# A change to a kernel

A Trainium2 kernel in Tile. Each change is traced through the code before it is run; then its result is given, and at the end why.

## The inputs

From the reference program:

~~~python
D_MODEL = 1024
BATCH = 1
SEQ = 2048
DEPTH = 1
D_MIX = D_MODEL
ATT_HEADS = 8
HEAD_DIM = 64
D_ATT = ATT_HEADS * HEAD_DIM
D_CONV = D_MIX - D_ATT
DILATED_PATTERNS = ((128, 1), (512, 4), (2048, 16))
ROPE_THETA = 500000.0
ROT_DIM = HEAD_DIM // 4
CONV_WIDTH = 31
N_MEM = 256
XATT_HEADS = 4
XATT_HEAD_DIM = D_MODEL // XATT_HEADS
D_FF = 4 * D_MODEL
D_IN = 3 * D_ATT + 2 * D_CONV
EPS = 1e-6
NEG_INF = -1e30
kernel_name = "hybrid_dilated_swa_conformer_encoder"
_drawn_inputs = setup_inputs
def setup_inputs(seed: int = 0) -> dict:
    key = jax.random.key(seed)
    ks = jax.random.split(key, 20)
    f32 = jnp.float32
    def w(k, shape, fan_in):
        return jax.random.normal(k, shape, f32) * (fan_in ** -0.5)
    def gain(k, shape):
        return 1.0 + 0.02 * jax.random.normal(k, shape, f32)
    return {
        "x": jax.random.normal(ks[0], (BATCH, SEQ, D_MODEL), f32),
        "mem": jax.random.normal(ks[1], (BATCH, N_MEM, D_MODEL), f32),
        "norm_mix_g": gain(ks[2], (DEPTH, D_MODEL)),
        "w_in": w(ks[3], (DEPTH, D_MODEL, D_IN), D_MODEL),
        "conv_w": w(ks[4], (DEPTH, CONV_WIDTH, D_CONV), CONV_WIDTH),
        "conv_b": 0.02 * jax.random.normal(ks[5], (DEPTH, D_CONV), f32),
        "conv_ln_g": gain(ks[6], (DEPTH, D_CONV)),
        "conv_ln_b": 0.02 * jax.random.normal(ks[7], (DEPTH, D_CONV), f32),
        "w_out": w(ks[8], (DEPTH, D_MIX, D_MODEL), D_MIX),
        "norm_x_g": gain(ks[9], (DEPTH, D_MODEL)),
        "norm_mem_g": gain(ks[10], (DEPTH, D_MODEL)),
        "w_xq": w(ks[11], (DEPTH, D_MODEL, D_MODEL), D_MODEL),
        "w_xk": w(ks[12], (DEPTH, D_MODEL, D_MODEL), D_MODEL),
        "w_xv": w(ks[13], (DEPTH, D_MODEL, D_MODEL), D_MODEL),
        "w_xo": w(ks[14], (DEPTH, D_MODEL, D_MODEL), D_MODEL),
        "norm_mlp_g": gain(ks[15], (DEPTH, D_MODEL)),
        "w_up": w(ks[16], (DEPTH, D_MODEL, D_FF), D_MODEL),
        "w_down": w(ks[17], (DEPTH, D_FF, D_MODEL), D_FF),
        "norm_final_g": gain(ks[18], (D_MODEL,)),
    }
def setup_inputs(seed=0):
    import zlib
    import numpy as np
    out = dict(_drawn_inputs(seed))
    spreads = {}
    factors = {'norm_mix_g': 5.658,
     'conv_b': 3.518,
     'conv_ln_g': 5.356,
     'conv_ln_b': 6.51,
     'norm_x_g': 8.0,
     'norm_mem_g': 8.0,
     'norm_mlp_g': 9.89,
     'norm_final_g': 8.463}
    for name, (base, spread) in spreads.items():
        noise = np.random.default_rng([zlib.crc32(name.encode()), seed]).standard_normal(out[name].shape)
        drawn = base * np.exp(spread * noise) if base else spread * noise
        out[name] = __import__('jax').numpy.asarray(drawn.astype(out[name].dtype))
    for name, factor in factors.items():
        out[name] = (out[name] * factor).astype(out[name].dtype)
    return out
~~~

## The kernel

This version passes the check below. Parts that the changes do not touch are left out, as marked.

~~~python
import math
from contextlib import ExitStack
from itertools import chain, islice
import numpy as np
import concourse.bass as bass
from concourse import mybir
from concourse.masks import make_identity
F32 = mybir.dt.float32
F32R = mybir.dt.float32r
F16 = mybir.dt.float16
BF16 = mybir.dt.bfloat16
I32 = mybir.dt.int32
AF = mybir.ActivationFunctionType
ALU = mybir.AluOpType
AX = mybir.AxisListType
PSUM = bass.MemoryType.PSUM
DRAM = bass.MemoryType.DRAM
P = 128
S = 2048
D = 1024
H = 8
HD = 64
DATT = 512
# ... lines 24 to 30 left out
KC = D // P
NG = S // 512
PADI = 16
ROW = 66
VW = 130
VR = 8 * VW
GV = {"mix": 0, "x": 8, "mlp": 16, "final": 24, "conv_b": 32, "ln_g": 36, "ln_b": 40}
def f(ap):
    return ap.bitcast(F32)
def hybrid_layer(ctx, tc, A, out):
    nc = tc.nc
    ACT, DVE, POOL, PE = nc.scalar, nc.vector, nc.gpsimd, nc.tensor
    def pool(name, space=None, stack=ctx, side="left"):
        kw = {"reuse_waits": "tile", "side": side} if space is None else {"space": space}
        return stack.enter_context(tc.tile_pool(name=name, bufs=1, **kw))
    def dma(o, i, q=None):
        (q or nc.sync).dma_start(o, i)
    dr = pool("dram", DRAM)
    top = pool("top", side="right")
    cst = pool("cst")
# ... lines 51 to 53 left out
    def ps(kind, name, shape=(P, 512), dtype=F32):
        if isinstance(banks[kind], str):
            kind = banks[kind]
        n = turn.get(kind, 0)
        turn[kind] = n + 1
        return psp.tile(list(shape), dtype, tag=f"bank{banks[kind][n % len(banks[kind])]}", name=name)
    last = {}
    def after(stack, *names):
        for nm in names:
            if nm in last:
                stack.enter_context(tc.issue_after(last[nm].ins))
    def pinned(gen, *names):
        while True:
            with ExitStack() as st:
                after(st, *names)
                if next(gen, st) is st:
                    return
            yield
    def weave(main, *sides):
        due = [0.0] * len(sides)
        for _ in main:
            for i, (side, rate) in enumerate(sides):
                due[i] += rate
                while due[i] >= 1:
                    due[i] -= 1
                    next(side, None)
    def drain(*gens):
# ... lines 81 to 89 stand in the diff
    cscr = [dr.tile([P, S], F32, name=f"cscr{c}") for c in range(4)]
    oscr = [[dr.tile([S, 2 * ROW], F32, name=f"oscr{p}_{q}") for q in (1, 2)] for p in range(4)]
    cath = [dr.tile([P, S], F32R, name=f"cath{k}") for k in range(KC)]
    catl = [dr.tile([P, S], F32R, name=f"catl{k}") for k in range(KC)]
    ascr = dr.tile([XH // 2, P, KC, 2, NMEM], F32, name="ascr")
    bscr = dr.tile([KC, P, KC, P], F32, name="bscr")
    BLK = ("b11", "b21", "b22", "t1", "t2", "t3", "t4")
    rscr = {(b, k): dr.tile([P, 512], F32, name=f"r{b}_{k}") for b in BLK for k in range(DFF // 256)}
    hscr = {(p, k): dr.tile([P, 512], F32, name=f"hs{p}_{k}") for p in (2, 3) for k in range(KC)}
    loscr = {(w, i): dr.tile([P, KC * P], F32R, name=f"lo{w}{i}") for w in "ud" for i in range(DFF // P)}
    ident = cst.tile([P, P], F32, name="ident")
    make_identity(nc, ident)
    ones = cst.tile([P, 4], F32, name="ones")
    DVE.memset(ones, 1.0)
    zero = cst.tile([P, 64], F32, name="zero")
    DVE.memset(zero, 0.0)
    mhalf = cst.tile([P, 1], F32, name="mhalf")
    DVE.memset(mhalf, -0.5)
    gv = cst.tile([P, 64], F32, name="gv")
    gm = cst.tile([P, 8], F32, name="gm")
    vinv = cst.tile([P, 4], F32, name="vinv")
    vmul = cst.tile([P, 4], F32, name="vmul")
    cw = cst.tile([P, 4, 32], F32, name="cw")
    rmem = cst.tile([P, 4], F32, name="rmem")
# ... lines 114 to 120 stand in the diff
        mvec = t2("mvec", F32, (8, P))
        dma(mvec, A["norm_mem_g"][0].rearrange("(k p) -> k p", p=P))
        pm = ps("c", "pmvec")
        PE.transpose(pm[:, 0:8], mvec, ident[0:8, 0:8])
        ACT.copy(gm, pm[:, 0:8])
    def setup():
        vecs, cwn = t2("vecs", F32, (64, P)), t2("cwn", F32, (32, DCONV))
        DVE.memset(vecs, 0.0)
        DVE.memset(cwn, 0.0)
        for nm, key in (("norm_mix_g", "mix"), ("norm_x_g", "x"), ("norm_mlp_g", "mlp"),
                        ("conv_b", "conv_b"), ("conv_ln_g", "ln_g"), ("conv_ln_b", "ln_b")):
            v = A[nm][0].rearrange("(k p) -> k p", p=P)
            dma(vecs[GV[key]:GV[key] + v.shape[0], :], v)
        dma(vecs[GV["final"]:GV["final"] + 8, :], A["norm_final_g"].rearrange("(k p) -> k p", p=P))
        dma(cwn[0:CW, :], A["conv_w"][0])
        pv = ps("c", "pvec")
        PE.transpose(pv[:, 0:64], vecs, ident[0:64, 0:64])
        for c in range(4):
            PE.transpose(pv[:, 64 + 32 * c:96 + 32 * c], cwn[:, c * P:(c + 1) * P], ident[0:32, 0:32])
# ... lines 140 to 142 left out
        top_ = t2("gtop", F32, (P, 8))
        DVE.tensor_tensor(gmix, g8, g8, op=ALU.mult)
        DVE.tensor_reduce(top_[:, 0:1], gmix, axis=AX.X, op=ALU.max)
        pg = ps("c", "pgain")
        bcast_rows(pg, top_[:, 0:1], 1)
        DVE.tensor_reduce(top_[:, 1:2], pg[:, 0:P], axis=AX.X, op=ALU.max)
        DVE.tensor_scalar(top_[:, 2:3], top_[:, 1:2], 2.0 ** -20, 1e-30, op0=ALU.mult, op1=ALU.max)
        pow2_below(top_[:, 4:5], top_[:, 2:3], top_[:, 3:4])
        DVE.reciprocal(back[:, 0:1], top_[:, 4:5])
        for i, x in enumerate((0.5, -0.125, 1024.0)):
            DVE.tensor_scalar(back[:, 1 + i:2 + i], back[:, 0:1], x, None, op0=ALU.mult)
        DVE.tensor_scalar(gmix, g8, top_[:, 4:5], None, op0=ALU.mult)
    def pow2_below(dst, v, t):
        POOL.tensor_tensor(t, v, mhalf, op=ALU.pow)
        DVE.tensor_scalar(dst.bitcast(I32), t.bitcast(I32), 0x7F800000, None, op0=ALU.bitwise_and)
    kept_scale = {}
    def wscale(raw, key, factor):
        if key not in kept_scale:
# ... lines 161 to 170 stand in the diff
            DVE.reciprocal(v[:, 3:4], c)
            DVE.tensor_scalar(e, v[:, 3:4], back[:, factor:factor + 1], None, op0=ALU.mult)
            kept_scale[key] = c, e
            yield
        else:
            yield
            yield
    def scaled_split(raw, c, hi, lo, eng):
        ACT.activation(raw, raw, AF.Copy, scale=c)
        ACT.copy(hi, raw)
        eng.tensor_tensor(lo, raw, hi, op=ALU.subtract)
    def wlin(kind, name):
        return lp.tile([P, 8, P], F32 if kind == "raw" else F16, tag="l" + kind, name=f"l{kind}_{name}",
                       bufs=3 if kind == "raw" else 2)
    def gain(key, k):
        if key == "mem":
            return gm[:, k:k + 1]
        c = GV[key] + k
        return gv[:, c:c + 1]
    def rstd_col(dst, ss_ps, n, stat):
        v = stat.tile([P, 8], F32, tag="st_v", name="st_v", bufs=2)
        t = stat.tile([P, 8], F32, tag="st_t", name="st_t", bufs=2)
        DVE.tensor_scalar(v[:, :n], ss_ps, 1.0 / D, EPS, op0=ALU.mult, op1=ALU.add)
        newton_rsqrt(dst, v[:, :n], t[:, :n])
    def newton_rsqrt(dst, v, t):
        POOL.tensor_tensor(dst, v, mhalf.to_broadcast([P, v.shape[1]]), op=ALU.pow)
        DVE.tensor_tensor(t, dst, dst, op=ALU.mult)
        DVE.scalar_tensor_tensor(t, t, -0.5, v, op0=ALU.mult, op1=ALU.mult)
        DVE.scalar_tensor_tensor(dst, t, 1.5, dst, op0=ALU.add, op1=ALU.mult)
    def bcast_rows(dst_ps, col, n):
        for j in range(n):
            PE.transpose(dst_ps[:, j * P:(j + 1) * P], col[:, j:j + 1].to_broadcast([P, P]), ident)
    def wsplit2(wp, raw, name, bufs=2, shape=(P, 8, P), lo_eng=None):
# ... lines 204 to 206 left out
        (lo_eng or DVE).tensor_tensor(lo, raw, f(hi), op=ALU.subtract)
# ... lines 208 to 212 left out
        PE.matmul(o, lh, rh, start=first, stop=False)
        PE.matmul(o, lh, rl, start=False, stop=False)
        last["pe"] = PE.matmul(o, ll, rh, start=False, stop=end)
    w_in, w_out = A["w_in"][0], A["w_out"][0]
# ... lines 217 to 222 left out
    def conv_unit(c, n, alloc, u):
        acc = alloc("acc", (P, 512), f"cacc{c}_{n}")
# ... lines 225 to 231 left out
    def conv_ln(n, alloc):
# ... lines 233 to 238 left out
        sm = alloc("sum", F32, f"lsum{n}")
        q = alloc("q", F32, f"lq{n}")
        col = [alloc(f"col{i}", F32, f"lcol{n}{i}", (P, 4)) for i in range(3)]
        def colsum(key):
            pc = ps("c", f"lps{n}{key}")
# ... lines 244 to 246 left out
        DVE.tensor_tensor(sm, cs[0], cs[1], op=ALU.add)
        DVE.tensor_tensor(sm, sm, cs[2], op=ALU.add)
        DVE.tensor_tensor(sm, sm, cs[3], op=ALU.add)
# ... lines 250 to 264 left out
        DVE.tensor_scalar(col[1], colsum("v"), 1.0 / DCONV, EPS, op0=ALU.mult, op1=ALU.add)
# ... lines 266 to 268 left out
        rb2 = ps("c", f"lrc{n}")
# ... lines 270 to 275 left out
        for c in range(4):
# ... lines 277 to 279 left out
            POOL.tensor_tensor(tl_, cs[c], f(th_), op=ALU.subtract)
# ... lines 281 to 283 left out
    early = ExitStack()
    wp = pool("weights")
    xna = {n: pool(f"x{n}", stack=lin) for n in (2, 3)}
    lp = pool("lin", stack=lin)
    small = lp.tile([P, P], F32, name="small")
    DVE.memset(small, 2.0 ** -30)
    xna.update({n: pool(f"x{n}", stack=early, side="right") for n in (0, 1)})
    XH_ = {}
    XL_ = {}
    def xpool(part, i, n, name):
        return xna[n].tile([P, 2, 512], F16, tag=f"x{part}{i}", name=name)
    def xtiles(n):
        for i in range(KC // 2):
# ... lines 297 to 306 stand in the diff
    def sumsq(sp, t, ss, j, n):
        for e in range(2):
            q = sp.tile([P, 512], BF16, tag="junk", name="junk", bufs=1)
            ACT.activation(q, t[e], AF.Square, accum_out=ss[:, n * e + j:n * e + j + 1])
    def rstd_nat(sp, nat, name):
        n = len(nat)
        ss = sp.tile([P, 8], F32, tag="ss", name=f"ss{name}", bufs=2)
        for j in range(n):
            sumsq(sp, nat[j], ss, j, n)
        r = sp.tile([P, 4], F32, tag="rs", name=f"rs{name}", bufs=2)
        DVE.tensor_tensor(ss[:, 0:n], ss[:, 0:n], ss[:, n:2 * n], op=ALU.add)
        rstd_col(r[:, 0:n], ss[:, 0:n], n, sp)
# ... lines 319 to 325 stand in the diff
        rbs = sp.tile([P, 512], F32, tag="rbs", name=f"rbs{n}", bufs=1)
        ACT.copy(rbs, rb)
        yield
        for k in range(KC):
            pt = ps("a", f"xt{n}_{k}")
            for j in range(4):
                PE.transpose(pt[:, j * P:(j + 1) * P], nat_cols(nat[j], k), ident)
            xt = sp.tile([P, 512], F32, tag="xt", name=f"xts{n}_{k}", bufs=3)
            DVE.tensor_copy(xt, pt)
            dma(xscr[k][:, 512 * n:512 * (n + 1)], xt)
            xv = sp.tile([P, 512], F32, tag="xv", name=f"xv{n}_{k}", bufs=2)
            DVE.scalar_tensor_tensor(xv, pt, gmix[:, k:k + 1], rbs, op0=ALU.mult, op1=ALU.mult)
            ACT.copy(XH_[k, n], xv)
            POOL.tensor_tensor(XL_[k, n], xv, XH_[k, n], op=ALU.subtract)
            yield
    def t2(name, dtype=F32, shape=(P, 512)):
        return lp.tile(list(shape), dtype, tag="t2", name=name, bufs=8)
    def memory(sp, mp):
        def mpool(part, i, n, name, shape, dtype=F32R):
            return mp.tile(list(shape), dtype, tag=f"m{n}{part}{i}", name=name)
        nat = [load_nat(sp, A["mem"][0, P * j:P * (j + 1), :], f"mn{j}") for j in range(2)]
        mh, ml = ([mpool(q, i, 3, f"m{q}{i}", (P, 4, NMEM)) for i in range(2)] for q in "hl")
        for k2 in range(KC // 2):
            pt = ps("b", f"mt{k2}")
            for e in range(2):
                for j in range(2):
                    PE.transpose(pt[:, e * 256 + j * P:e * 256 + (j + 1) * P],
                                 nat_cols(nat[j], 2 * k2 + e), ident)
            for e in range(2):
                k = 2 * k2 + e
                hv, lv = mh[k // 4][:, k % 4, :], ml[k // 4][:, k % 4, :]
                src = pt[:, e * 256:(e + 1) * 256]
                ACT.activation(hv, src, AF.Copy, scale=gain("mem", k))
# ... lines 359 to 372 left out
                raw = wp.tile(list(shape), F32, tag="raw", name=f"mraw_{name}", bufs=2)
# ... lines 374 to 378 left out
        def split(src, name, shape=(P, 8, P)):
# ... lines 380 to 440 left out
        for h in range(XH):
# ... lines 442 to 445 left out
            for mc in range(2):
                for nh in range(2):
# ... lines 448 to 454 left out
                    ev = t2(f"eb{h}{mc}{nh}")
# ... lines 456 to 459 left out
    def run(gens, steps):
        live = list(zip(gens, steps))
        while live:
            for g in list(live):
                for _ in range(g[1]):
                    if next(g[0], live) is live:
                        live.remove(g)
                        break
    def linear(wh, wl, n):
        pt = ps("mm", "lin")
        drain(linear_steps(pt, wh, wl, n))
        return pt
    def linear_steps(pt, wh, wl, n):
        for k in range(KC):
            mm3(pt, wh[:, k, :], wl[:, k, :], XH_[k, n], XL_[k, n], k == 0, k == KC - 1)
            if k < KC - 1:
                yield
    def pipeline(*units):
        stage = {}
        def to(i, n):
            while i < len(units) and stage.get(i, 0) < n:
                stage[i] = stage.get(i, 0) + 1
                next(units[i], None)
        to(0, 4)
        to(1, 3)
# ... lines 485 to 495 stand in the diff
            raw = wlin("raw", f"{x}{c}{ns[0]}")
            dma(raw, wcols(w_in, c0))
            yield
            yield from wscale(raw, f"{x}{c}", 1 if x == "g" else 0)
            sc, e = kept_scale[f"{x}{c}"]
            if x == "a" and not fine:
                DVE.tensor_scalar(cwu[:, c], cw[:, c], e, None, op0=ALU.mult)
            wh, wl = wlin("whi", f"{x}{c}{ns[0]}"), wlin("wlo", f"{x}{c}{ns[0]}")
            scaled_split(raw, sc, wh, wl, POOL)
            yield
            for n in ns:
                pt = ps("mm", "lin")
                for _ in linear_steps(pt, wh, wl, n):
                    if fine:
                        yield
                if x == "g":
                    sig[n] = t2(f"sig{c}_{n}")
                    ACT.activation(sig[n], pt, AF.Tanh, scale=e)
                else:
                    u = t2(f"u{c}_{n}")
                    last["dve"] = DVE.scalar_tensor_tensor(u, sig[n], 1.0, pt, op0=ALU.add, op1=ALU.mult)
                    dma(uscr[c][:, 15 + 512 * n:15 + 512 * (n + 1)], u)
                yield
        return unit("g", 3 * DATT + DCONV + c * P), unit("a", 3 * DATT + c * P)
    def vscale():
        for pr in range(4):
            sq = [t2(f"vsq{pr}{q}", F32, (P, 4, P)) for q in range(2)]
            for q in range(2):
                dma(sq[q], wcols(w_in, 2 * DATT + P * pr, rows=(4 * q, 4 * q + 4)))
            for q in range(2):
                ACT.activation(sq[q], sq[q], AF.Square)
            POOL.tensor_tensor(sq[0], sq[0], sq[1], op=ALU.add)
# ... lines 528 to 530 left out
            with ExitStack() as st:
                after(st, "pe", "dve")
                pc = ps("c", f"vss{pr}")
# ... lines 534 to 544 left out
    def lin_v():
        wh, wl = (lbv.tile([P, 8, 512], F16, tag=f"wv{q}", name=f"wv{q}") for q in "hl")
        raws = {}
        def load(e):
            raws[e] = wp.tile([P, 8, P], F32, tag="raw", name=f"raw_v{e}", bufs=2)
            dma(raws[e], wcols(w_in, 2 * DATT + P * e))
        def split(e):
            with ExitStack() as st:
                after(st, "pe")
                pc = ps("c", f"vbc{e}")
                bcast_rows(pc, vmul[:, e:e + 1], 1)
            DVE.tensor_tensor(raws[e], raws[e], pc[:, 0:P].unsqueeze(1).to_broadcast([P, KC, P]), op=ALU.mult)
            es = slice(e * P, (e + 1) * P)
            ACT.copy(wh[:, :, es], raws[e])
            POOL.tensor_tensor(wl[:, :, es], raws[e], wh[:, :, es], op=ALU.subtract)
        load(0)
        load(1)
        yield
        split(0)
        split(1)
        load(2)
        load(3)
        yield
        yield
        split(2)
        split(3)
        yield
        for t in range(4 * NG):
            n, j = divmod(t, 4)
            pt = ps("mm", f"v_{t}")
            for k in range(KC):
                sl = slice(j * P, (j + 1) * P)
                mm3(pt, XH_[k, n][:, sl], XL_[k, n][:, sl], wh[:, k, :], wl[:, k, :], k == 0, k == KC - 1)
            st = lbv.tile([P, 8, VW], F16, tag="vst", name=f"vst_{t}", bufs=4)
            POOL.memset(st[:, :, HD:HD + 2], 1.0)
            p3 = pt.rearrange("p (h d) -> p h d", d=HD)
            ACT.activation(st[:, :, 0:HD], p3, AF.Copy, scale=2.0 ** -10)
            last["dve"] = DVE.scalar_tensor_tensor(st[:, :, HD + 2:VW], p3, 2.0 ** -10, st[:, :, 0:HD], op0=ALU.mult,
                                                   op1=ALU.subtract)
# ... lines 584 to 589 stand in the diff
            h, d = divmod(c * P + p, 48)
            m = min(48 - d, P - p)
            o.append((p, h, 16 + d, m))
            p += m
        return o
    def lin_qk(isq, c):
        base = 0 if isq else DATT
        nm = f"{'q' if isq else 'k'}{c}"
        v = w_in.rearrange("(k p) m -> p k m", p=P)
        raw = wlin("raw", nm)
        if c == "r":
            for k in range(KC):
# ... lines 602 to 608 stand in the diff
            for x in range(2):
                rv = raw.rearrange("p k (h x j) -> p k h x j", x=2, j=8)[:, :, :, x, :]
                hv = hi[:, :, x * 64:(x + 1) * 64].rearrange("p k (j h) -> p k h j", h=H)
                lv = lo[:, :, x * 64:(x + 1) * 64].rearrange("p k (j h) -> p k h j", h=H)
                ACT.copy(hv, rv)
                DVE.tensor_tensor(lv, rv, hv, op=ALU.subtract)
        else:
# ... lines 616 to 622 stand in the diff
        def rope(n):
            t = []
            for i in range(2 if c == "r" else 0):
                t.append(t2(f"rope{i}_{nm}{n}"))
                dma(t[i], A["rope"][i, :, 512 * n:512 * (n + 1)])
            return t
        nxt = rope(0)
        yield
# ... lines 631 to 649 stand in the diff
            pt = linear(hi, lo, n)
            if c == "r":
                ct, sn = rc
                sw = t2(f"sw_{nm}{n}")
                ACT.copy(sw[0:64], pt[64:128])
                ACT.copy(sw[64:128], pt[0:64])
                last["dve"] = DVE.tensor_tensor(ct, pt, ct, op=ALU.mult)
                POOL.tensor_tensor(sn, sw, sn, op=ALU.mult)
                POOL.tensor_tensor(ct, ct, sn, op=ALU.add)
                src = ct
            else:
                src = pt
# ... lines 662 to 679 stand in the diff
                          None if z else nc.scalar)
            yield
    def ln_tiles(pl):
        def alloc(role, dtype, name, shape=(P, 512)):
            if role[:3] == "col":
                return pl.tile(list(shape), F32, tag="cl_" + role, name=name)
            if role[:2] == "cs":
                return pl.tile(list(shape), F32, tag="u" if role[2] < "2" else "acc", name=name, bufs=2)
            return pl.tile(list(shape), dtype, tag="vr", name=name, bufs=2)
        return alloc
    def conv_units(pl, n, cs=(0, 1, 2, 3), ahead=True):
        def alloc(role, shape, name):
            return pl.tile(list(shape), F32, tag=role, name=name, bufs=2)
        u = conv_load(cs[0], n, alloc)
        yield
        yield
        for i, c in enumerate(cs):
            nxt = conv_load(cs[i + 1], n, alloc) if ahead and i + 1 < len(cs) else None
            yield from conv_unit(c, n, alloc, u)
            u = nxt or (conv_load(cs[i + 1], n, alloc) if i + 1 < len(cs) else None)
    def conv(pl, n):
        yield from pinned(conv_units(pl, n), "dve")
        yield from conv_ln(n, ln_tiles(pl))
    def both(*gens):
        for _ in zip(*gens):
            yield
        drain(*gens)
    def edges():
        zrow = wp.tile([16, 1, VR], F16, tag="raw", name="zrow", bufs=2)
        DVE.memset(zrow, 0.0)
        zb = zrow.to_broadcast([16, 16, VR])
        for t0 in (0, 256 + S):
            dma(vtok[t0:t0 + 256].rearrange("(q x) e -> q x e", q=16), zb)
        for c in range(4):
            dma(uscr[c][:, 0:15], zero[:, 0:15])
            dma(uscr[c][:, 15 + S:2080], zero[:, 0:17])
    with ExitStack() as st:
        sp = pool("stage", stack=st)
        setup0()
        mp = pool("mem", stack=st)
        mg = memory(sp, mp)
        next(mg)
        next(mg)
        setup()
# ... lines 724 to 753 stand in the diff
    kq = pool("att_keys", stack=attn, side="right")
    aq = pool("att_q", stack=attn, side="right")
    mask = pool("mask", stack=attn, side="right").tile([P, 6 * 256 + P], F32, name="mask")
    dma(mask, A["masks"])
    wk = pool("att_work", stack=attn, side="right")
    wk.tile([P, 144], F32, name="wpad")
    def att_probs(pat, m, so, dst, mn):
        nk = dst.shape[1]
        last["dve"] = DVE.tensor_tensor_reduce(dst, so, mask[:, 256 * m:256 * m + nk], 1.0, 3e38, ALU.add, ALU.min, mn)
        last["act"] = ACT.activation(dst, dst, AF.Exp, bias=mn, scale=-1.0)
    def att_turn(sm):
        pt = ps("T", "pt", (P, 4, P))
        for j in range(4):
            last["pe"] = PE.transpose(pt[:, j, :], sm[:, j, :], ident)
        ph = wk.tile([P, 4, P], F16, tag="ph", name="ph", bufs=3)
        pl = wk.tile([P, 4, P], F16, tag="pl", name="pl", bufs=3)
        ACT.copy(ph, pt)
        DVE.tensor_tensor(pl, pt, ph, op=ALU.subtract)
        return ph, pl
    def att_pv(o, th_, tl_, vv, first, end):
        PE.matmul(o, th_, vv[:, 0:HD + 1], start=first, stop=False)
# ... lines 775 to 813 stand in the diff
        o8 = {}
        def unit(rq, qh, ql):
            if rq % 2 == 0:
                o8[0] = p2_.tile([P, 8, ROW], F32, tag="o3", name=f"o3_{h}{rq}", bufs=2)
# ... lines 818 to 835 stand in the diff
            opt = ps("O", "opt3", (P, 4, HD + 1))
            for z in range(4):
                att_pv(opt[:, z], ph[:, z], pl[:, z], vt[2][:, 4 * rq + z, hh * VW:(hh + 1) * VW], True, True)
            if rq % 2:
                ACT.copy(os_[:, :, 0:HD + 1], opt)
            else:
                DVE.tensor_copy(os_[:, :, 0:HD + 1], opt)
            if rq % 2:
                dma(oscr[pr][1].rearrange("(p r) (h e) -> p r h e", r=16, h=2)[:, 4 * rq - 4:4 * rq + 4, hh], o2,
                    nc.gpsimd)
        for rq in range(4):
            if rq == 0:
                q[1] = far_q(h, 1)
            yield unit(rq, *(x[:, 512 * (rq % 2):512 * (rq % 2) + 512] for x in q[rq // 2]))
            if rq == 2 and h < H - 1:
                q[0] = far_q(h + 1, 0)
    cats = {}
    def combine(p, pr, o0):
# ... lines 854 to 864 left out
        sm_ = top.tile([P, 5, 8], F32, tag="csm", name=f"csm{p}{pr}")
        e3 = top.tile([P, 3, 4, 2], F32, tag="ce", name=f"ce{p}{pr}")
# ... lines 867 to 895 left out
        for i in range(3):
            src = ld[:, i - 1, :, :, 0:HD] if i else o0[:, :, :, 0:HD]
# ... lines 898 to 902 left out
        ct = [cats[0][x, pr] if end else aq.tile([P, 512], F32R, tag=f"ct{x}", name=f"ct{x}{p}{pr}") for x in "hl"]
# ... lines 904 to 914 left out
    def att_units(p, far, then):
# ... lines 916 to 921 left out
        def load_v(pr, pats):
# ... lines 923 to 931 left out
            if 1 in pats:
                vt[1] = aq.tile([P, 4, 2, 2 * VW], F16, tag="v2", name=f"v2_{p}{pr}")
                for c in range(2):
                    src = vtok[512 * (p + c):512 * (p + c) + 512, es].rearrange("(i a b) e -> b a i e", a=4, b=4)
                    for b in range(4):
                        dma(vt[1][:, b, c], src[b])
        def unit(pr, hh, pat, g, k, q_, opt, o0):
            if pat and not g and not hh:
                o1[0] = (far if far and pr % 2 == 0 else aq).tile([P, 4, 2, ROW], F32, tag="o1", name=f"o1_{p}{pr}")
            os_ = o1[0] if pat else o0
            sp_ = ps("S", "s")
            sm = wk.tile([P, 4, P], F32, tag="sm", name="sm", bufs=3)
            probs = []
            for z in range(2):
                blk = 2 * g + z
                if pat == 0:
                    qs = slice(P * blk, P * blk + P)
                    kv = k[:, :, 8 * blk + 12:8 * blk + 28].rearrange("p r (c i) -> p c r i", c=2)
                    m = 0 if 4 * p + blk == 0 else (2 if 4 * p + blk == 15 else 1)
                else:
                    qs = slice(P * blk, P * blk + P) if not far else slice(blk, 512, 4)
                    kv = k[:, blk:16:4, 0:64].rearrange("p r (c i) -> p c r i", c=2)
# ... lines 954 to 962 left out
            ph, pl = att_turn(sm)
# ... lines 964 to 1009 left out
    def att(p, far=None):
        comb = iter(())
        def then(pr, o0):
            nonlocal comb
            drain(comb)
# ... lines 1015 to 1017 left out
        for u in chain(att_units(p, far, then), (None, None)):
            if u:
                next(u)
            yield
            if a:
                next(a)
            if b:
                next(b, None)
            next(comb, None)
            yield
            a, b = u, a
        for _ in comb:
            yield
    turn_w = [0]
    def wpost(src, name, shape=(P, 8, P)):
        raw = wp.tile(list(shape), F32, tag="raw", name=f"raw_{name}", bufs=2)
        dma(raw, src)
        n = turn_w[0]
        turn_w[0] += 1
        return wsplit2(wq if n % 4 > 1 else wp, raw, name, shape=shape)
    wout = {}
    def ahead(m):
        raw = wp.tile([P, 8, P], F32, tag="raw", name=f"raw_o0{m}", bufs=2)
        dma(raw, wcols(w_out, m * P))
        yield
        yield
        yield
        wout[m] = wsplit2(wp, raw, f"o0{m}")
        turn_w[0] += 1
        yield
    banks.update(mm=(0, 1), S=(3, 4), T=(5, 6), O=(7, 2), c="T")
# ... lines 1049 to 1055 stand in the diff
        for _ in range(38):
            next(rest)
        c01 = []
        def ln_alloc(role, dtype, name, shape=(P, 512)):
            if role[:3] == "col":
                return top.tile(list(shape), F32, tag="cl_" + role, name=name)
            if role in ("cs0", "cs1"):
                if not c01:
                    c01.append(aq.tile([P, 2, 512], F32, tag="ld", name="lc01"))
                return c01[0][:, int(role[2])]
            if role in ("cs2", "cs3", "sum"):
                return aq.tile(list(shape), F32, tag={"cs2": "cth", "cs3": "ctl", "sum": "cat"}[role], name=name)
            return t2(name, dtype)
        ln0 = pinned(conv_ln(0, ln_alloc), "pe")
        first = pinned(att(0, p2_), "pe")
        weave(islice(first, 50), (ln0, 0.33), (rest, 0.75))
        drain(ln0)
        weave(islice(first, 74), (rest, 0.75))
        drain(rest)
    lin.close()
    banks.update(mm=(0, 1, 2), O=(7,))
    wq_st = ExitStack()
    wq = pool("w_post", stack=wq_st, side="right")
    zp = pool("post_z")
    dense = ExitStack()
    xp_ = pool("post_x", stack=dense)
    yp = pool("post_y", stack=dense)
    pp = pool("post", stack=dense)
    conv_st = ExitStack()
    cv = pool("conv", stack=conv_st)
    def tmp(name, bufs=4, dtype=F32, shape=(P, 512)):
        return pp.tile(list(shape), dtype, tag="tmp", name=name, bufs=bufs)
# ... lines 1088 to 1100 left out
    def rstd_from(ssum):
        pc = ps("c", "nps")
# ... lines 1103 to 1117 left out
        for q, src in (("h", cath), ("l", catl)):
# ... lines 1119 to 1121 left out
    def resid_linear(load, rhs, korder, resid, hs, ssum, key, y, name, steps=False, done=None):
# ... lines 1123 to 1145 left out
        return {(q, k): ytile(q, k, f"{name}{q}{p}_{k}") for k in range(KC) for q in "hl"}
# ... lines 1147 to 1210 left out
    def wmlp(p, src, w, i, shape):
# ... lines 1212 to 1216 left out
        raw = wp.tile(list(shape), F32, tag="raw", name=f"raw_{w}1_{i}", bufs=2)
# ... lines 1218 to 1220 left out
        pl = wq if n % 4 > 1 else wp
# ... lines 1222 to 1285 left out
    class Chain:
# ... lines 1287 to 1289 left out
        def steps(self, make):
# ... lines 1291 to 1302 left out
    drain(first)
# ... lines 1304 to 1326 left out
    Y = {}
    def block(pl, b):
        Y[b] = {q: [pl.tile([P, 512], F32R, tag=f"{b}{q}{k}", name=f"Y{b}{q}{k}") for k in range(4)] for q in "hl"}
# ... lines 1330 to 1341 left out
    def swap_late():
# ... lines 1343 to 1345 left out
        for k in range(KC):
            yn2.append(yb2.tile([P, 512], F32, tag=f"{('t1', 't4')[k // 4]}l{k % 4}", name=f"yn2_{k}"))
            b = Y["b21" if k > 3 else "b11"]
            POOL.tensor_tensor(yn2[k], f(b["h"][k % 4]), f(b["l"][k % 4]), op=ALU.add)
    drain(before_mlp(3, h3, swap_late))
# ... lines 1351 to 1361 left out
    def late_tile(b, k):
        t = Y.setdefault(b, {"h": [], "l": []})
        for q in "hl":
            t[q].append(ybl[0].tile([P, 512], F32R, tag=f"{b}{q}{k}", name=f"Y{b}{q}{k}"))
# ... lines 1366 to 1372 left out
        DVE.tensor_tensor(t1b, n[0], yn2[k], op=ALU.subtract)
        DVE.tensor_tensor(t2b, n[1], t1b, op=ALU.subtract)
# ... lines 1375 to 1378 left out
        DVE.tensor_tensor(t3b, n[1], n[0], op=ALU.subtract)
# ... lines 1380 to 1391 left out
    def wpair(pl, t, name, shape=(P, 8, P)):
        return wsplit2(pl, t, name, shape=shape)
    def wraw(src, name):
        raw = wp.tile([P, 8, P], F32, tag="raw", name=f"raw_{name}", bufs=2)
# ... lines 1396 to 1442 left out
        DVE.tensor_tensor(u2, b2, c1, op=ALU.add)
# ... lines 1444 to 1448 left out
        DVE.tensor_tensor(u3, b2, c1, op=ALU.add)
        if not done:
            prod(b3, a5, "t1", True)
        DVE.tensor_tensor(r22, b3, u3, op=ALU.add)
        r21 = u3
        DVE.tensor_tensor(r21, b4, u3, op=ALU.add)
# ... lines 1455 to 1483 left out
    banks.update(X=(0, 1, 2, 3), Y=(4, 5, 6, 7), c=(4, 5, 6, 7))
# ... lines 1485 to 1496 left out
    def wsplits(name, srcs):
        n = turn_w[0]
        turn_w[0] += 1
        pl = wq if n % 4 > 1 else wp
# ... lines 1501 to 1506 left out
    def sweep(tag, blocks, weights, kinds):
        acc = []
# ... lines 1509 to 1527 left out
        raw = wp.tile([P, 2, 512], F32, tag="raw", name=f"raw_da{k}", bufs=2)
# ... lines 1529 to 1532 left out
        raw = wd_.tile([P, 512], F32, tag="araw", name=f"raw_db{k}", bufs=4)
        dma(raw, w_rows(k + NP, 1))
        DVE.tensor_tensor(keep[k], raw, keep[k], op=ALU.subtract)
        return [raw, keep[k]]
    def w_third(k):
        raw = wd_.tile([P, 2, 512], F32, tag="araw", name=f"raw_dc{k}", bufs=4)
# ... lines 1539 to 1543 left out
        DVE.tensor_tensor(keep[k], r12, keep[k], op=ALU.subtract)
        return [r12, raw[:, 0]]
    def plus(dst, src, eng):
        eng.tensor_tensor(dst, dst, src, op=ALU.add)
    def join(out, a, b):
        DVE.tensor_tensor(out, a, b, op=ALU.add)
# ... lines 1550 to 1587 left out
        yield from rows_out(p, [fin[p, m] for m in range(KC)], r,
                            lambda c, g: op_.tile([P, 512], F32, tag="o", name=f"ot{p}{c}{g}", bufs=4), "c")
# ... lines 1590 to 1592 left out
    drain(rows(2))
# ... lines 1594 to 1600 left out
    drain(rows(3))
def _constants():
# ... lines 1603 to 1609 left out
    t2 = (4 * (32 * c - 16 + i) + a).reshape(-1)[None, :]
# ... lines 1611 to 1620 left out
    sg = np.where(np.arange(P) < 64, -1.0, 1.0).astype(np.float32)[:, None]
    rope = np.stack([cos[j], sg * sin[j]]).astype(np.float32)
    return {"masks": np.ascontiguousarray(masks), "rope": np.ascontiguousarray(rope)}
_INS = ['x', 'mem', 'norm_mix_g', 'w_in', 'conv_w', 'conv_b', 'conv_ln_g', 'conv_ln_b', 'w_out', 'norm_x_g',
        'norm_mem_g', 'w_xq', 'w_xk', 'w_xv', 'w_xo', 'norm_mlp_g', 'w_up', 'w_down', 'norm_final_g']
_OUTS = [((1, 2048, 1024), 'float32')]
def kernel(**inputs):
# ... lines 1628 to 1634 left out
    src = {n: inputs[n] for n in _INS}
# ... lines 1636 to 1641 left out
    for i, (shape, dtype) in enumerate(_OUTS):
        dt = _mybir.dt.from_np(_np.dtype(dtype))
        outs.append(nc.dram_tensor(f"out_{i}_dram", shape, dt, kind="ExternalOutput").ap())
# ... lines 1645 to 1649 left out
~~~

## The check

Each version is built for the chip and then run in the instruction-level simulator with its race detector on. The run must end, and the outputs must be finite and agree with the reference within bounds. A version can fail by a data race, a semaphore race, a deadlock, NaN or inf, wrong values, a read of memory that it has not written, or a refusal by the build. The simulator fills memory that was never written with NaN and refuses most reads of bytes that still belong to an earlier tile. Tile gives a tile its slot at its first write; tiles of one tag take their slots in the order in which the code first writes them, while other ready work may be reordered; a deadlock over slots is found when the kernel is built. The race detector takes semaphore waits and drains, with what follows from them, as order. Queue order serves between TensorE's matmuls and transposes, except in the row-tile case below; on another engine it does not order a compute instruction's write after an earlier compute instruction's read, whatever the distance. It also counts as data races, when nothing orders them, two engines on one PSUM bank and 32-partition quadrant, reads included; two matmuls from different row tiles of one tiling mode into one bank and quadrant; and two Pool instructions in which different Q7 cores both read or both write the same 16 partitions, the cores being counted from each operand's start partition. A wait on an engine's compute instruction covers its earlier compute instructions. Most reads of SBUF or PSUM bytes last written under another tensor's name are refused, padding included.

## Change 1, to the kernel above

~~~diff
--- before.py
+++ after.py
@@ -81,9 +81,9 @@
         for g in gens:
             for _ in g:
                 pass
-    kscr = dr.tile([2, HD, H, 16, 160], F32R, name="kscr")
-    qscr = dr.tile([2, HD, H, S], F32R, name="qscr")
-    qfar = dr.tile([2, HD, H, 16, P], F32R, name="qfar")
+    kscr = dr.tile([2, HD, H, 16, 160], F16, name="kscr")
+    qscr = dr.tile([2, HD, H, S], F16, name="qscr")
+    qfar = dr.tile([2, HD, H, 16, P], F16, name="qfar")
     vtok = dr.tile([256 + S + 256, VR], F16, name="vtok")
     uscr = [dr.tile([P, 2080], F32, name=f"uscr{c}") for c in range(4)]
     xscr = [dr.tile([P, S], F32, name=f"xscr{k}") for k in range(KC)]
@@ -114,7 +114,7 @@
     cst.tile([P, 48], F32, name="cpad")
     cwu = cst.tile([P, 4, 32], F32, name="cwu")
     gmix = cst.tile([P, 8], F32, name="gmix")
-    back = cst.tile([P, 4], F32, name="back")
+    back = cst.tile([P, 8], F32, name="back")
     wscl = cst.tile([P, 32], F32, name="wscl")
     lin = ExitStack()
     def setup0():
@@ -161,10 +161,14 @@
             i = 2 * len(kept_scale)
             junk = lp.tile([P, 8, P], BF16, tag="sqj", name=f"sqj_{key}")
             v = lp.tile([P, 4], F32, tag="sqv", name=f"sqv_{key}", bufs=2)
-            ACT.activation(junk, raw, AF.Square, accum_out=v[:, 0:1])
-            yield
-            pc = ps("c", f"sqs_{key}")
-            PE.matmul(pc[:, 0:1], small, v[:, 0:1], start=True, stop=True)
+            with ExitStack() as st:
+                after(st, "pe")
+                ACT.activation(junk, raw, AF.Square, accum_out=v[:, 0:1])
+            yield
+            with ExitStack() as st:
+                after(st, "pe")
+                pc = ps("c", f"sqs_{key}")
+                PE.matmul(pc[:, 0:1], small, v[:, 0:1], start=True, stop=True)
             DVE.tensor_scalar(v[:, 1:2], pc[:, 0:1], 1e-30, None, op0=ALU.max)
             c, e = wscl[:, i:i + 1], wscl[:, i + 1:i + 2]
             pow2_below(c, v[:, 1:2], v[:, 2:3])
@@ -297,10 +301,10 @@
             for part, dst in (("h", XH_), ("l", XL_)):
                 t = xpool(part, i, n, f"x{part}{i}_{n}")
                 dst[2 * i, n], dst[2 * i + 1, n] = t[:, 0], t[:, 1]
-    def load_nat(sp, src, name, bufs=10):
+    def load_nat(sp, src, name, bufs=10, q=None):
         t = [sp.tile([P, 512], F32, tag="nat", name=f"{name}_{e}", bufs=bufs) for e in range(2)]
         for e in range(2):
-            dma(t[e], src[:, 512 * e:512 * e + 512])
+            dma(t[e], src[:, 512 * e:512 * e + 512], q)
         return t
     def nat_cols(t, k):
         return t[k // 4][:, (k % 4) * P:(k % 4 + 1) * P]
@@ -319,7 +323,7 @@
         return r
     def xprep(sp, n):
         xtiles(n)
-        nat = [load_nat(sp, A["x"][0, 512 * n + P * j:512 * n + P * (j + 1), :], f"xn{n}_{j}") for j in range(4)]
+        nat = [load_nat(sp, A["x"][0, 512 * n + P * j:512 * n + P * (j + 1), :], f"xn{n}_{j}", q=nc.gpsimd if n else None) for j in range(4)]
         r = rstd_nat(sp, nat, f"x{n}")
         rb = ps("c", f"rb{n}")
         bcast_rows(rb, r, 4)
@@ -485,11 +489,11 @@
         to(2, 1)
         for i, u in enumerate(units):
             to(i + 1, 4)
-            to(i + 2, 2)
             to(i + 3, 1)
             for _ in u:
                 yield
-                to(i + 2, 3)
+                to(i + 2, 2)
+            to(i + 2, 3)
     def glu(c, ns, fine=False):
         sig = {}
         def unit(x, c0):
@@ -584,6 +588,32 @@
             dma(vtok[256 + P * t:256 + P * (t + 1)], st.rearrange("p h e -> p (h e)"))
             if t % 2:
                 yield
+    def qkscale():
+        acc = top.tile([P, 16], F32, tag="qka", name="qka")
+        for k in range(KC):
+            for x in range(2):
+                t = t2(f"qks{k}{x}")
+                dma(t, w_in[P * k:P * k + P, DATT * x:DATT * x + DATT])
+                with ExitStack() as st:
+                    after(st, "pe")
+                    ACT.activation(t, t, AF.Square, accum_out=acc[:, 8 * x + k:8 * x + k + 1])
+            yield
+        v = top.tile([P, 4], F32, tag="qkv", name="qkv")
+        DVE.tensor_reduce(v[:, 0:2], acc.rearrange("p (x k) -> p x k", x=2), axis=AX.X, op=ALU.add)
+        yield
+        with ExitStack() as st:
+            after(st, "pe")
+            pc = ps("c", "qkp")
+            PE.matmul(pc[:, 0:2], small, v[:, 0:2], start=True, stop=True)
+        DVE.tensor_scalar(v[:, 0:2], pc[:, 0:2], 1e-30, None, op0=ALU.max)
+        DVE.reciprocal(v[:, 2:3], v[:, 1:2])
+        DVE.tensor_tensor(v[:, 2:3], v[:, 2:3], v[:, 0:1], op=ALU.mult)
+        DVE.tensor_scalar(v[:, 2:3], v[:, 2:3], 2.0 ** -60, 2.0 ** 60, op0=ALU.max, op1=ALU.min)
+        pow2_below(v[:, 3:4], v[:, 2:3], v[:, 1:2])
+        DVE.tensor_scalar(back[:, 2:3], back[:, 2:3], v[:, 3:4], None, op0=ALU.mult)
+        DVE.reciprocal(v[:, 0:1], v[:, 3:4])
+        DVE.tensor_scalar(back[:, 4:5], back[:, 0:1], v[:, 0:1], None, op0=ALU.mult)
+        yield
     def segs(c):
         o, p = [], 0
         while p < P:
@@ -602,7 +632,7 @@
                 dma(raw[:, k, :].rearrange("p (h j) -> p h j", j=16),
                     v[:, k, base:base + DATT].rearrange("p (h d) -> p h d", d=HD)[:, :, 0:16])
             yield
-            yield from wscale(raw, nm, 2 if isq else 0)
+            yield from wscale(raw, nm, 2 if isq else 4)
             sc, e = kept_scale[nm]
             hi, lo = wlin("whi", nm), wlin("wlo", nm)
             ACT.activation(raw, raw, AF.Copy, scale=sc)
@@ -616,7 +646,7 @@
             for p, h, d, m in segs(c):
                 dma(raw[:, :, p:p + m], v[:, :, base + h * HD + d:base + h * HD + d + m])
             yield
-            yield from wscale(raw, nm, 2 if isq else 0)
+            yield from wscale(raw, nm, 2 if isq else 4)
             sc, e = kept_scale[nm]
             hi, lo = wlin("whi", nm), wlin("wlo", nm)
             scaled_split(raw, sc, hi, lo, POOL)
@@ -631,19 +661,19 @@
         def store(d, t, tail, q=None):
             if c != "r":
                 for p, h, d0, m in segs(c):
-                    dma(f(d[(slice(d0, d0 + m), h) + tail]), f(t[p:p + m]), q)
+                    dma(d[(slice(d0, d0 + m), h) + tail], t[p:p + m], q)
             else:
                 v = d[(slice(0, 16), slice(0, H)) + tail]
-                dma(f(v.rearrange("d h s -> (d h) s" if len(tail) == 1 else "d h r i -> (d h) r i")), f(t), q)
+                dma(v.rearrange("d h s -> (d h) s" if len(tail) == 1 else "d h r i -> (d h) r i"), t, q)
         w = 64 if isq else 80
         for n in range(NG):
             hf = n // 2
             i0 = 0 if isq or hf else PADI
             if n % 2 == 0:
-                far = [lbk.tile([P, 16, 80], F32R, tag=f"st{x}", name=f"st{x}_{nm}{hf}", bufs=2)[:, :, 0:w] for x in "hl"]
+                far = [lbk.tile([P, 16, 80], F16, tag=f"st{x}", name=f"st{x}_{nm}{hf}", bufs=2)[:, :, 0:w] for x in "hl"]
                 if not isq:
                     for t in far:
-                        POOL.memset(f(t[:, :, 64:] if hf else t[:, :, 0:PADI]), 0.0)
+                        POOL.memset(t[:, :, 64:] if hf else t[:, :, 0:PADI], 0.0)
             rc = nxt
             if n + 1 < NG:
                 nxt = rope(n + 1)
@@ -662,18 +692,18 @@
             sl = slice(i0 + 32 * (n % 2), i0 + 32 * (n % 2) + 32)
             fh, fl = (t[:, :, sl].rearrange("p r i -> p i r") for t in far)
             if isq:
-                o = t2(f"qh_{nm}{n}", F32R)
-                l = lbk.tile([P, 512], F32R, tag="ql", name=f"ql_{nm}{n}", bufs=3)
+                o = lbk.tile([P, 512], F16, tag="qo", name=f"qo_{nm}{n}", bufs=3)
+                l = lbk.tile([P, 512], F16, tag="ql", name=f"ql_{nm}{n}", bufs=3)
                 ACT.activation(o, src, AF.Copy, scale=e)
-                last["dve"] = DVE.scalar_tensor_tensor(l, src, e, f(o), op0=ALU.mult, op1=ALU.subtract)
+                last["dve"] = DVE.scalar_tensor_tensor(l, src, e, o, op0=ALU.mult, op1=ALU.subtract)
                 cols = (slice(512 * n, 512 * (n + 1)),)
                 for z, (t, ft) in enumerate(((o, fh), (l, fl))):
                     store(qscr[z], t, cols, None if z else nc.scalar)
-                    POOL.tensor_copy(f(ft), f(t).rearrange("p (i r) -> p i r", r=16))
+                    POOL.tensor_copy(ft, t.rearrange("p (i r) -> p i r", r=16))
             else:
                 s3 = src.rearrange("p (i r) -> p i r", r=16)
                 ACT.activation(fh, s3, AF.Copy, scale=e)
-                last["dve"] = DVE.scalar_tensor_tensor(fl, s3, e, f(fh), op0=ALU.mult, op1=ALU.subtract)
+                last["dve"] = DVE.scalar_tensor_tensor(fl, s3, e, fh, op0=ALU.mult, op1=ALU.subtract)
             if n % 2:
                 for z, t in enumerate(far):
                     store((qfar if isq else kscr)[z], t, (slice(0, 16), slice(w * hf, w * hf + w)),
@@ -724,30 +754,23 @@
         run([mg, chain(xprep(sp, 0), xprep(sp, 1))], (3, 1))
         banks["mm"] = (0, 1, 2, 5, 6)
         early01 = (0, 1)
-        units = list(chain(glu(0, early01), glu(1, early01)))
+        units = [u for c in range(4) for u in glu(c, early01)]
         units += [lin_qk(isq, c) for c in ("r", 0, 1, 2) for isq in (False, True)]
-        steps = pipeline(*units, *glu(2, early01), *glu(3, early01), lin_v())
+        steps = pipeline(*units, lin_v())
         next(steps)
         later = chain(xprep(sp, 2), xprep(sp, 3))
-        weave(islice(steps, 7), (later, 2.5))
-        drain(later)
+        qks = qkscale()
+        weave(islice(steps, 15), (later, 1.3), (qks, 0.75))
+        drain(later, qks)
     edges()
     vsc = vscale()
-    with ExitStack() as st:
-        lbk = pool("lin_k", stack=st)
-        cu = pool("conv0", stack=st)
-        conv0 = pinned(conv_units(cu, 0, (0, 1), False), "dve")
-        weave(islice(steps, 31), (vsc, 0.42), (conv0, 0.58))
-        drain(vsc, conv0)
-        next(steps)
-    with ExitStack() as st:
-        lbv = pool("lin_v", stack=st)
-        cu = pool("conv0b", stack=st)
-        conv0 = pinned(conv_units(cu, 0, (2, 3), False), "dve")
-        for _ in range(4):
-            next(steps)
-        weave(islice(steps, 4), (conv0, 1))
-        weave(steps, (conv0, 2.2))
+    with ExitStack() as st0:
+        cu = pool("conv0", stack=st0)
+        conv0 = pinned(conv_units(cu, 0, (0, 1, 2, 3), False), "dve")
+        lbk = lbv = pool("lin_kv", stack=st0)
+        weave(islice(steps, 31), (vsc, 0.6), (conv0, 0.85))
+        drain(vsc)
+        weave(steps, (conv0, 1.5))
         drain(conv0)
     early.close()
     attn = ExitStack()
@@ -775,39 +798,39 @@
         PE.matmul(o[:, 0:HD], th_, vv[:, HD + 2:VW], start=False, stop=False)
         last["pe"] = PE.matmul(o, tl_, vv[:, 0:HD + 1], start=False, stop=end)
     def low_parts(pl, n, bufs, tag):
-        t = [pl.tile([P, n], F32R, tag=f"{tag}{i}", name=f"{tag}{i}") for i in range(bufs)]
+        t = [pl.tile([P, n], F16, tag=f"{tag}{i}", name=f"{tag}{i}") for i in range(bufs)]
         for x in t:
-            POOL.memset(f(x[64:P]), 0.0)
+            POOL.memset(x[64:P], 0.0)
         return t
     def keys_of(h, p):
-        k = kq.tile([P, 16, 64], F32R, tag="k", name=f"k{p}{h}", bufs=2)
-        dma(f(k), f(kscr[:, :, h].rearrange("x d r i -> (x d) r i")[:, :, 32 * p:32 * p + 64]))
-        return k
+        k = kq.tile([P, 16, 160], F16, tag="k", name=f"k{p}{h}", bufs=2)
+        dma(k, kscr[:, :, h].rearrange("x d r i -> (x d) r i"))
+        return k[:, :, 32 * p:32 * p + 64]
     def load_keys(h, p, slot=0):
         k = None
         if p:
             k = keys_of(h, p)
-        qh = kq.tile([P, 512], F32R, tag="qh", name=f"qh{p}{h}", bufs=2)
+        qh = kq.tile([P, 512], F16, tag="qh", name=f"qh{p}{h}", bufs=2)
         ql = qlow[slot]
         cols = slice(512 * p, 512 * p + 512)
         for x in range(2):
-            dma(f(qh[64 * x:64 * x + 64]), f(qscr[0, :, h, cols]))
-        dma(f(ql[0:64]), f(qscr[1, :, h, cols]))
+            dma(qh[64 * x:64 * x + 64], qscr[0, :, h, cols])
+        dma(ql[0:64], qscr[1, :, h, cols])
         return k, (qh, ql)
     def turned(h, p, q):
-        qh = kq.tile([P, 512], F32R, tag="qh", name=f"qt{p}{h}", bufs=2)
+        qh = kq.tile([P, 512], F16, tag="qh", name=f"qt{p}{h}", bufs=2)
         for d, t in ((qh, q[0]), (qlow[1][0:64], q[1][0:64])):
             POOL.tensor_copy(d.rearrange("p (b i) -> p b i", b=4), t.rearrange("p (i b) -> p b i", b=4))
         return qh, qlow[1]
     def far_keys(p2_, h):
-        k = p2_.tile([P, 16, 144], F32R, tag="k3", name=f"k3_{h}", bufs=2)
-        dma(f(k), f(kscr[:, :, h].rearrange("x d r i -> (x d) r i")[:, :, 0:144]))
+        k = p2_.tile([P, 16, 160], F16, tag="k3", name=f"k3_{h}", bufs=2)
+        dma(k, kscr[:, :, h].rearrange("x d r i -> (x d) r i"))
         return k
     def far_q(h, e):
-        t = kq.tile([P, 1024], F32R, tag="k", name=f"qh3_{h}{e}", bufs=2)
+        t = kq.tile([P, 1024], F16, tag="k", name=f"qh3_{h}{e}", bufs=2)
         ql = qlow3[e]
         for x, d in ((0, t[0:64]), (0, t[64:P]), (1, ql[0:64])):
-            dma(f(d), f(qfar[x, :, h, 8 * e:8 * e + 8, :].rearrange("d r i -> d (r i)")))
+            dma(d, qfar[x, :, h, 8 * e:8 * e + 8, :].rearrange("d r i -> d (r i)"))
         return t, ql
     def att_far(p2_, h, k, vt, q):
         pr, hh = divmod(h, 2)
@@ -818,18 +841,13 @@
             o2 = o8[0]
             os_ = o2[:, 4 * (rq % 2):4 * (rq % 2) + 4]
             sm = wk.tile([P, 4, P], F32, tag="sm", name="sm", bufs=3)
-            sg = []
-            for g in range(2):
-                sg.append(ps("S", "s3"))
-                for e in range(2):
-                    z = 2 * g + e
-                    o = sg[g][:, 256 * e:256 * e + 256]
-                    kv = k[:, 4 * rq + 2 * g:4 * rq + 2 * g + 2, PADI:PADI + P]
-                    PE.matmul(o, qh[:, P * z:P * z + P], kv, start=True, stop=False)
-                    last["pe"] = PE.matmul(o, ql[:, P * z:P * z + P], kv, start=False, stop=True)
+            sg = ps("S", "s3")
             for z in range(4):
-                o = sg[z // 2][:, 384 * (z % 2):384 * (z % 2) + P]
-                att_probs(2, 6, o, sm[:, z], os_[:, z, HD + 1:HD + 2])
+                kv = k[:, 4 * rq + z, PADI:PADI + P]
+                PE.matmul(sg[:, P * z:P * z + P], qh[:, P * z:P * z + P], kv, start=True, stop=False)
+                last["pe"] = PE.matmul(sg[:, P * z:P * z + P], ql[:, P * z:P * z + P], kv, start=False, stop=True)
+            for z in range(4):
+                att_probs(2, 6, sg[:, P * z:P * z + P], sm[:, z], os_[:, z, HD + 1:HD + 2])
             yield
             ph, pl = att_turn(sm)
             yield
@@ -1049,7 +1067,6 @@
     qlow = low_parts(kq, 512, 2, "ql")
     with ExitStack() as st:
         p2_ = pool("att_far", stack=st, side="right")
-        p2_.tile([P, 16, 144], F32R, tag="k3", name="k3", bufs=2)
         qlow3 = low_parts(p2_, 1024, 2, "ql3")
         p2_.tile([P, 176], F32, name="farpad")
         rest = pinned(pipeline(*(u for c in range(4) for u in glu(c, (2, 3), True)), ahead(0), ahead(1)), "pe")
~~~

### Trace

1. Hunks in order.
   - `kscr`, `qscr`, `qfar` become F16. `back` goes from 4 to 8 columns.
   - `wscale`: its square and matmul are wrapped in `after(st, "pe")`.
   - `load_nat`/`xprep`: the loads for n > 0 go to the gpsimd queue.
   - `pipeline`: stage 2 of unit i+2 moves into the loop, stage 3 after it.
   - New `qkscale`: `top` tags `qka` and `qkv`, `t2` tiles, one PSUM tile, writes to `back[:, 2:3]` and `back[:, 4:5]`.
   - `lin_qk`: factor 4 for k, F16 stores, new tag `qo`.
   - Driver: all glu units first, `qks` woven at 0.75, one pool `lin_kv`, one conv generator.
   - Attention: F16 q/k tiles, k tiles 160 wide, four score blocks in one bank, the early `k3` tile removed.

2. F16 operands. Is every reader converted? `qh`, `ql`, `k` and `k3` are all F16, so both matmul operands match. The stores drop `f()` on both sides, and DMAs run F16 to F16 without a cast, so HWDGE queues remain legal. The ACT and DVE writes of `o`, `l`, `fh` and `fl` go to SBUF, so the 4-byte PSUM write rule does not apply. The `POOL.tensor_copy` calls read and write SBUF only. Closed.

3. Are the wider key loads written first? `far` is stored with `w = 80`, at columns 0:80 for hf 0 and 80:160 for hf 1. The memset covers 0:16 in half 0 and 64: in half 1. With `i0 = 16` in half 0, n = 0 and 1 fill 16:48 and 48:80; in half 1 they fill 0:32 and 32:64. All 160 columns are therefore written. Later slices such as `32 * p:32 * p + 64` end at 160 for p = 3. Closed.

4. Score bank in `att_far`. Four blocks of 128 fp32 columns fill one 2 KiB bank. Each `start=True` clears the bank's bits, but not its data, as the Trainium skill's PSUM page states. Block z is finished by its `stop=True` matmul before block z+1 starts, so nothing accumulates on a cleared partial sum. Closed.

5. Space. The merged pool holds `st` 4 × 2560 = 10240 B, `qo` + `ql` 6 × 1024 = 6144 B, `wv` 2 × 8192 = 16384 B and `vst` 4 × 2080 = 8320 B, in all 41088 B against 26624 B for the old larger pool. The old `stage` and `mem` pools are closed by then. In attention the `k` slot grows 1024 B and `k3` falls from 9216 to 5120 B. The overall total cannot be formed from the printed lines.

6. `lbk` and `lbv` binding. The first use of `lbk` is the fifth `next` on a `lin_qk` unit, the first use of `lbv` the first `next` on `lin_v`. The glu units are 0 to 7, q "r" is 8, k "r" is 9 and `lin_v` is 16. `lin_v` starts through `to(i + 3, 1)` at i = 13, after `lbk = lbv = pool(...)`. Closed.

7. `vmul` before `lin_v`. `split(0)` runs in `lin_v`'s second stage, during unit 14, after about 25 steps of the new weave. `vsc` at 0.6 has then had about 15 calls. Its yield count lies in omitted lines, so the verdict does not rest on it.

8. `qkscale` legality. Sixteen columns of `acc` are written, `8 * x + k` for x in 0, 1 and k in 0..7, before the reduce reads them. `small` is set earlier. `back[:, 4:5]` has one writer, this generator. POOL touches only SBUF in `pow2_below`. Legal; what remains is when it is traced relative to its users.

9. Does every `wscale` with factor 2 or 4 come after `qkscale`'s last part? Tile takes dependencies in trace order, so the generators must be stepped by hand.
   - A glu unit yields at raw load (1), square (2), scale (3), split (4), then once per n (5, 6). After four prestages it gives two pipeline steps. Steps 1 and 2 are unit 0, 13 and 14 are unit 6, 15 and 16 are unit 7.
   - A `lin_qk` unit's third `next` runs `DVE.tensor_scalar(e, v[:, 3:4], back[:, factor:factor + 1], ...)`, which reads `back`.
   - Unit 8 receives that third `next` from `to(i + 2, 3)` after unit 6's loop, while step 15 is being produced. `to(8, 4)` follows at i = 7, before step 15 yields.

10. The `qks` calls. `next(steps)` takes step 1, so weave iteration j takes step j + 1, and step 15 is iteration 14. `weave` runs the main step before the sides. At 0.75 the due values run 0.75, 1.5, 1.25, 1.0, three calls per four iterations: nine calls after 12 iterations, none in the 13th. Calls 1 to 8 cover the k loop. Call 9 does the `tensor_reduce` and yields. Call 10 contains the matmul, `v[:, 3:4]` and both writes to `back`; it comes in iteration 14, after the main step.

11. So q "r" computes its `e` with the old `back[:, 2:3]`, that is −0.125 · `back[:, 0:1]`, and caches it in `kept_scale`. Does k "r" also escape? Unit 9 gets `to(9, 3)` after unit 7's loop, in step 17, after `drain(later, qks)`. It reads the completed `back[:, 4:5]`, equal to `back0 / v3`. Units 10, 12 and 14 (q 0, 1, 2) read the scaled column 2. Only the rotary q rows miss the factor. No unwritten byte is read, because column 2 was set in `setup`. Tile orders the later write after the early read, so this is neither a race nor a NaN.

12. Does the missing factor matter? `v2` is Σq²/Σk², and `pow2_below` takes `v2 ** -0.5`, then keeps only the exponent bits. The q and k weights are Gaussian with the same spread, so the ratio lies within a fraction of a percent of 1. If Σq² ≤ Σk², the result is 1 and the missed factor is harmless. If Σq² is slightly larger, 0.999 is masked to 0.5. Rotary q then stays whole while rotary k is doubled, so the 16 rotary dimensions enter the scores at twice their weight. With `norm_mix_g` near 5.66 the logits are large, and the softmax changes grossly. Which side the drawn weights fall on cannot be found by hand.

13. Remaining places. The `after(st, "pe")` edges bind only PE instructions and point to earlier ones, so they form no cycle. An F16 high part plus F16 low part keeps about 22 bits, and values of this size stay far from overflow. The raw slots (3) cover units i+1 to i+3, since a raw tile is released at the split.

14. Weighing. The one fault found is definite in order: the rotary q scale is read one `qks` call too early. Its effect depends on whether the power-of-two factor is 1 or 0.5, close to even on these draws. Any input with Σq² above Σk² gives finite but wrong values. No race, slot cycle or illegal operand appeared. The forecast leans to wrong values, with a substantial chance that the factor is 1 and the run passes.

Verdict before the run: it gives wrong values (chance of passing: 45 in 100).

### Result

The version read memory that it had not written, or went out of bounds.

~~~text
RuntimeError: Attempt to read data for sbuf tensor back_324 (id: 18) accessed memory that's uninitialized
~~~

## Trying a fix

The message names `back`, read where it was never written. `setup` writes columns 0 to 3; `back[:, 4:5]` is written only by the tenth part of `qkscale`. `units` takes `isq in (False, True)`, so unit 8 is k "r", factor 4, not q "r" as steps 6 and 11 hold; the unit number and call order of steps 9 and 10 hold. Its `e` is formed by `to(8, 3)` while step 15 is produced, the main step of weave iteration 14. At rate 0.75, `qks` has had nine calls by then, as `int(13 * 0.75)` gives; the tenth follows that read. The change's factor 4 and its rate 0.75 together set it off. Ten calls must end within 13 iterations. Rate 1 supplies them in ten, ahead of every factor 2 reader too; initialising column 4 would only give a wrong scale.

~~~diff
--- before.py
+++ after.py
@@ -761,5 +761,5 @@
         later = chain(xprep(sp, 2), xprep(sp, 3))
         qks = qkscale()
-        weave(islice(steps, 15), (later, 1.3), (qks, 0.75))
+        weave(islice(steps, 15), (later, 1.3), (qks, 1))
         drain(later, qks)
     edges()
~~~

Both `back` writes now come in iteration 10, three iterations before any `lin_qk` unit asks for its scale, so k "r" and all q units use a matching pair of factors. The `t2` tiles of `qkscale` come two per iteration beside at most a few live `sig` and `u` tiles in eight slots, so no slot cycle is expected. The remaining risks are hidden faults: the unprinted yield count of `vscale` before `lin_v`, and the space total. Chance of passing: 77 in 100.

The patched version passed the check.

The pass confirms that writing column 4 earlier ends the refusal. The distance given before the run was one short: the writes are traced in iteration 10 and the first `lin_qk` unit forms its scale in iteration 14, four iterations later, with three whole iterations between. The run does not test other rates; the count asks only that the tenth call come by the end of iteration 13. The patch cures the fault and gives up only the wider spread of `qkscale` over the steps. `vmul` rests on a similar call count: `split(0)` reads it before `drain(vsc)`, and `vscale`'s yields are unprinted. The patched version was not run on a chip.

## Why change 1 failed

The deciding rule is the check's refusal of unwritten memory; the code supplies the order, since Tile takes dependencies in trace order and makes no read wait for a write traced later. Before the change k units used factor 0, whose column `setup` writes ahead of every unit. By the code a chip would take `e` for rotary k from leftover bytes, so it would be harmed too (not run).

The trace in hindsight. Step 6 went wrong: "q "r" is 8, k "r" is 9". The order of `isq in (False, True)` was assumed rather than read. The counts in steps 9 and 10 hold, and they already put unit 8's read ahead of the tenth call.

Step 11 then fails in both halves. Its "No unwritten byte is read" is the failure itself, and q "r", whose third `next` falls in step 17 after `drain(later, qks)`, reads column 2 after it was scaled. Its "Units 10, 12 and 14 (q 0, 1, 2)" carries the same swap: those are k units, and q 0, 1, 2 are units 11, 13 and 15. The missing factor on rotary q that step 12 weighs therefore does not exist, in the failing version or the patched version. Step 14's forecast of wrong values rested on that swap.

To carry over. When a change adds a generator that produces a value inside a weave, count its calls up to the reader's exact `next`, and read the comprehension's loop order to learn which unit, and so which column, that reader is.
